# A change to a kernel

A Trainium2 kernel in raw Bass for eight cores. Each change is traced through the code before it is run; then its result is given, and at the end why.

## The inputs

From the reference program:

~~~python
D_MODEL = 1024
BATCH = 8
SEQ = 4096
DEPTH = 1
DEC_BATCH = 128
DEC_SEQ = 1
PAST_LEN = 16384
N_META = 16
MIX_WIDTH = D_MODEL
ATTN_WIDTH = MIX_WIDTH // 2
POOL_WIDTH = MIX_WIDTH - ATTN_WIDTH
HEAD_DIM = 64
N_HEADS = ATTN_WIDTH // HEAD_DIM
N_KV_HEADS = max(1, N_HEADS // 4)
GQA_GROUP = N_HEADS // N_KV_HEADS
WINDOW = 128
BLOCK = 128
SM_SCALE = HEAD_DIM ** -0.5
POOL_WINDOWS = (2, 4, 8, 16)
N_POOL_GROUPS = len(POOL_WINDOWS)
POOL_GROUP_WIDTH = POOL_WIDTH // N_POOL_GROUPS
POOL_STATE = max(POOL_WINDOWS) - 1
D_FF = ((8 * D_MODEL // 3 + 127) // 128) * 128
CONV_WIDTH = 3
CONV_STATE = CONV_WIDTH - 1
QKV_WIDTH = (N_HEADS + 2 * N_KV_HEADS) * HEAD_DIM
IN_WIDTH = QKV_WIDTH + POOL_WIDTH
RMS_EPS = 1e-6
F32 = jnp.float32
def setup_inputs(seed: int = 0) -> dict:
    key = jax.random.key(seed)
    ks = jax.random.split(key, 24)
    def nrm(k, shape, scale):
        return jax.random.normal(k, shape, F32) * scale
    def gain(k, shape):
        return 1.0 + nrm(k, shape, 0.05)
    return {
        'x_prompt': nrm(ks[0], (BATCH, SEQ, D_MODEL), 1.0),
        'x_sample': nrm(ks[1], (DEC_BATCH, DEC_SEQ, D_MODEL), 1.0),
        'cache_k': nrm(ks[2], (DEPTH, DEC_BATCH, WINDOW, N_KV_HEADS, HEAD_DIM), 1.0),
        'cache_v': nrm(ks[3], (DEPTH, DEC_BATCH, WINDOW, N_KV_HEADS, HEAD_DIM), 1.0),
        'state_pool': nrm(ks[4], (DEPTH, DEC_BATCH, POOL_STATE, POOL_WIDTH), 1.0),
        'state_conv': nrm(ks[5], (DEPTH, DEC_BATCH, CONV_STATE, 2 * D_FF), 1.0),
        'meta': nrm(ks[6], (N_META, D_MODEL), 1.0),
        'w_in': nrm(ks[7], (DEPTH, D_MODEL, IN_WIDTH), D_MODEL ** -0.5),
        'b_in': nrm(ks[8], (DEPTH, IN_WIDTH), 0.02),
        'sinks': nrm(ks[9], (DEPTH, N_HEADS), 1.0),
        'w_pool': nrm(ks[10], (DEPTH, N_POOL_GROUPS, POOL_GROUP_WIDTH, POOL_GROUP_WIDTH), POOL_GROUP_WIDTH ** -0.5),
        'pool_scale': 1.0 + nrm(ks[11], (DEPTH, POOL_WIDTH), 0.1),
        'g_attn_out': gain(ks[12], (DEPTH, ATTN_WIDTH)),
        'g_pool_out': gain(ks[13], (DEPTH, POOL_WIDTH)),
        'w_o': nrm(ks[14], (DEPTH, MIX_WIDTH, D_MODEL), MIX_WIDTH ** -0.5),
        'g_pre_mix': gain(ks[15], (DEPTH, D_MODEL)),
        'g_post_mix': gain(ks[16], (DEPTH, D_MODEL)),
        'g_pre_ffn': gain(ks[17], (DEPTH, D_MODEL)),
        'g_post_ffn': gain(ks[18], (DEPTH, D_MODEL)),
        'w_up': nrm(ks[19], (DEPTH, D_MODEL, 2 * D_FF), D_MODEL ** -0.5),
        'conv_w': nrm(ks[20], (DEPTH, CONV_WIDTH, 2 * D_FF), CONV_WIDTH ** -0.5),
        'conv_b': nrm(ks[21], (DEPTH, 2 * D_FF), 0.02),
        'w_down': nrm(ks[22], (DEPTH, D_FF, D_MODEL), D_FF ** -0.5),
    }
~~~

## The kernel

This version passes the check below. Parts that the changes do not touch are left out, as marked.

~~~python
import contextlib
import numpy as np
import concourse.bass as bass
import concourse.mybir as mybir
from concourse.bass_utils import run_bass_kernel_spmd
F32 = mybir.dt.float32
BF16 = mybir.dt.bfloat16
AF = mybir.ActivationFunctionType
ALU = mybir.AluOpType
AX = mybir.AxisListType
D = 1024
NIN = 1280
DFF = 2816
# ... lines 14 to 18 left out
HAL = 16
# ... lines 20 to 25 left out
class Banks:
    def __init__(self):
        self.freed_by = {}
    def claim(self, bank, sem, value):
        before = self.freed_by.get(bank)
        self.freed_by[bank] = (sem, value)
        return before
def build_program():
# ... lines 34 to 78 left out
    with contextlib.ExitStack() as top:
        t = Names()
        s = Names()
        def sb(stack, name, shape, dtype):
            return stack.enter_context(nc.sbuf_tensor(name, list(shape), dtype))
        def ring(stack, name, shape, dtype, n):
            return [sb(stack, "%s%d" % (name, i), shape, dtype) for i in range(n)]
        def sem(name):
            return top.enter_context(nc.semaphore(name))
        t.ps = top.enter_context(nc.psum_tensor("ps", [128, 8, 512], F32))
        t.ident_f = sb(top, "ident_f", [128, 128], F32)
# ... lines 90 to 92 left out
        t.stat = ring(top, "stat", [128, 8], F32, 8)
        W_up01 = sb(top, "W_up01", [128, 24576], BF16)
        W_in = sb(top, "W_in", [128, 8 * NIN], BF16)
# ... lines 96 to 98 left out
        t.W_in = W_in[:].rearrange("p (c n) -> p c n", c=8)
# ... lines 100 to 113 left out
        s.g_ev = sem("g_ev")
        s.g_mm = sem("g_mm")
        s.v_sb = sem("v_sb")
        s.v_mm = sem("v_mm")
# ... lines 118 to 120 left out
        s.qk = sem("qk")
        s.pt_sb = sem("pt_sb")
        s.pt_tr = sem("pt_tr")
        s.attn = sem("attn")
        s.pv = sem("pv")
# ... lines 126 to 133 stand in the diff
        s.z = sem("z")
        s.wo_mm = sem("wo_mm")
        s.d_kc = sem("d_kc")
# ... lines 137 to 159 left out
        s.u0 = sem("u0")
        s.z_mm = sem("z_mm")
        s.z0 = sem("z0")
        s.d_x = [sem("d_x0"), sem("d_x1")]
        s.a_sq = sem("a_sq")
        s.u_halo = sem("u_halo")
        s.scores = sem("scores")
        s.p_zero = sem("p_zero")
        s.sd = sem("sd")
# ... lines 169 to 174 stand in the diff
        s.g_sq = sem("g_sq")
        s.s_max = sem("s_max")
        s.s_exp = sem("s_exp")
# ... lines 178 to 181 left out
        s.a_ms = sem("a_ms")
        s.a_rstd = sem("a_rstd")
        s.rd = sem("rd")
# ... lines 185 to 191 stand in the diff
        s.d_win = [sem("d_win0"), sem("d_win1"), sem("d_win2"), sem("d_win3")]
        s.d_wo = [sem("d_wo0"), sem("d_wo1"), sem("d_wo2"), sem("d_wo3")]
        s.x_zero = sem("x_zero")
# ... lines 195 to 228 left out
        with contextlib.ExitStack() as s1:
            t.W_o = sb(s1, "W_o", [128, 8, D], BF16)
# ... lines 231 to 240 left out
            t.B = sb(s1, "B", [128, 8, 256], BF16)
# ... lines 242 to 259 left out
            t.rd = ring(s1, "rd", [128, 8], F32, 2)
            t.P = ring(s1, "P", [128, 4, 256], BF16, 2)
            t.PT = ring(s1, "PT", [128, 8, 128], BF16, 2)
            t.attn = ring(s1, "attn_sb", [128, 512], F32, 2)
            t.mix_in = ring(s1, "mix_in", [128, D], BF16, 2)
            t.mixT = sb(s1, "mixT", [128, 8, 128], BF16)
            t.z = ring(s1, "z", [128, D], F32, 2)
            t.q0T = sb(s1, "q_b0", [128, 4, 128], BF16)
            t.k0m = sb(s1, "k0m", [128, 16], BF16)
# ... lines 269 to 274 stand in the diff
            t.ws0 = sb(s1, "ws0", [128, 4, NS], F32)
            t.A0 = sb(s1, "A0", [128, 4, 32], F32)
            t.B0 = sb(s1, "B0", [128, 3, 32], F32)
# ... lines 278 to 356 left out
def bank(t, i):
    return t.ps[:, i, :]
def bank_bf(t, i):
    return t.ps[:, i, :].bitcast(BF16).rearrange("p (c t) -> p c t", c=8)
def mean_sq(e, t, s, st, out, in_, n, done):
    e.tensor_scalar(out=out, in0=in_, scalar1=1.0 / n, scalar2=EPS, op0=ALU.mult, op1=ALU.add).then_inc(done, 1)
# ... lines 363 to 378 stand in the diff
        return None, None
    return super_of(B) + 1, (B - 1) % 4
def norm_of_slot(p):
    B = ORD[p]
    return B + 8 if 0 < B <= 24 else None
def norm_after_slot(p):
    for n in range(p + 1, NSLOT):
        if norm_of_slot(n) is not None:
            return norm_of_slot(n) if norm_of_slot(p) is not None or p < 0 else None
    return None
# ... lines 389 to 397 stand in the diff
        if before:
            pe.wait_ge(before[0], before[1])
    def a_tr(a):
        pe.wait_ge(s.a_xb, a + 1)
        wait_bank(claim(TRB, s.a_xT, a + 1))
# ... lines 403 to 432 stand in the diff
        k0 = 240 if B == 0 else 0
        for g in range(2):
            wait_bank(claim(QKB[g], s.probs, 8 * p + 4 * half + 2 * g + 2))
# ... lines 436 to 448 left out
        ins.then_inc(s.qk, 1)
    def pt(p, half):
        pe.wait_ge(s.probs, 8 * p + 4 * half + 4)
        wait_bank(claim(PTB, s.pt_sb, 2 * p + half + 1))
        for n in range(8):
            ins = pe.transpose(out=bank_bf(t, PTB)[:, n, :], in_=t.P[half][:, n // 2, (n % 2) * 128:(n % 2 + 1) * 128],
                               identity=t.ident_b[:])
        ins.then_inc(s.pt_tr, 1)
    def pv(p):
        B = ORD[p]
        if B > 0:
            pe.wait_ge(s.v_sb, B)
        pe.wait_ge(s.pt_sb, 2 * p + 2)
        wait_bank(claim(PVB, s.attn, p + 1))
# ... lines 463 to 472 stand in the diff
        if B == 0:
            pe.wait_ge(s.dd0, 5)
            dd = t.dd0
        else:
            pe.wait_ge(s.dd, 4 * super_of(B))
# ... lines 478 to 504 stand in the diff
            wait_bank(claim(TRB, s.kt_sb, p + 1))
            for i in range(4):
                ins = pe.transpose(out=bank(t, TRB)[:, i * 128:(i + 1) * 128], in_=t.Kc[:, 4 * p + i, :], identity=t.ident_f[:])
            ins.then_inc(s.kt_tr, 1)
        elif p == 4:
# ... lines 510 to 512 left out
            wait_bank(claim(TRB, s.s_sb, 2))
# ... lines 514 to 517 left out
        elif p == 5:
            pe.wait_ge(s.s_sb, 2)
            wait_bank(claim(TRB, s.s_all, 1))
            pe.transpose(out=bank(t, TRB)[:, 0:128], in_=t.St[:], identity=t.ident_f[:]).then_inc(s.s_mm, 1)
# ... lines 522 to 559 left out
        ins = pe.transpose(out=bank(t, PTB)[:, i * 44:(i + 1) * 44], in_=t.cw_in[0:44, i, :], identity=t.ident_f[0:44, 0:44])
# ... lines 561 to 574 left out
    for i, c0 in enumerate((512, 0, 128, 256)):
# ... lines 576 to 580 left out
    for c in range(8):
        ins = pe.matmul(out=bank(t, 6)[:, 0:128], lhsT=t.W_in[:, c, 384:512], rhs=x0[:, c, :], start=(c == 0), stop=(c == 7))
    ins.then_inc(s.z_mm, 1)
    pe.wait_ge(s.cw_sb, 1)
    claim(PTB, s.z0, 1)
    for c in range(8):
        ins = pe.matmul(out=bank(t, PTB)[:, 0:256], lhsT=x0[:, c, :], rhs=t.W_in[:, c, 512:768], start=(c == 0), stop=(c == 7))
    ins.then_inc(s.z_mm, 1)
    claim(7, s.z0, 2)
# ... lines 590 to 596 stand in the diff
    for B in range(1, 5):
# ... lines 598 to 637 stand in the diff
        if a >= 2:
            act.wait_ge(s.a_tr, a - 1)
        act.activation(out=t.xb[a % 2][:], in_=t.x[a % 2][:], func=AF.Square, accum_out=t.ssq[a % 2][:, 0:1]).then_inc(s.a_sq, 1)
    def evacuate(sn, name):
        n = chunk_no(sn, name)
        ps = bank(t, st.ring[(sn, name)])
        act.wait_ge(s.g_mm, n + 1)
        if name == "k":
            out, bias, scale = t.kT[sn % 2][:, 128:640], t.fm[:, 4:5], 1.0
        elif name[0] == "q":
            i = int(name[1])
            out, bias, scale = t.qT[sn % 2][:, i, :], t.fmq[:, i:i + 1], 0.125
        else:
            g = int(name[1])
            act.wait_ge(s.u_halo, sn)
            out, bias, scale = t.uT[:, g, HAL:HAL + 512], t.fm[:, 6 + g:7 + g], 1.0
        act.activation(out=out, in_=ps, func=AF.Identity, bias=bias, scale=scale).then_inc(s.g_ev, 1)
    def exps(p, half, js):
        B = ORD[p]
        k0 = 240 if B == 0 else 112 if B == 1 else 0
        for j in js:
            act.wait_ge(s.scores, 4 * p + 2 * half + j + 1)
            for i in range(2):
                h = heads(half, j)[i]
# ... lines 662 to 669 stand in the diff
                               bias=t.nm[p % 2][:, h:h + 1], scale=1.0, accum_out=t.den[p % 2][:, h:h + 1]).then_inc(s.probs, 1)
    def sink_exp(p):
        act.wait_ge(s.sd, p + 1)
        act.activation(out=t.es[p % 2][:], in_=t.sd[p % 2][:], func=AF.Exp).then_inc(s.es, 1)
    def pt_evac(p):
        act.wait_ge(s.pt_tr, 2 * p + 2)
        if p > 0:
            act.wait_ge(s.pv, p)
        act.copy(out=t.PT[1][:], in_=bank_bf(t, PTB)).then_inc(s.pt_sb, 1)
    def f_sq_attn(p):
        act.wait_ge(s.attn, p + 1)
        if ORD[p] == 0:
            act.wait_ge(s.attn_s, 1)
        if p >= 2:
            act.wait_ge(s.g_tr, p - 1)
        act.activation(out=t.mix_in[p % 2][:, 0:512], in_=t.attn[p % 2][:], func=AF.Square,
                       accum_out=t.ssq[2 + p % 2][:, 0:1]).then_inc(s.f_sq, 1)
    def f_sq_pool(p):
# ... lines 688 to 703 stand in the diff
            act.copy(out=t.KT[:, p * 512:(p + 1) * 512], in_=bank(t, TRB)).then_inc(s.kt_sb, 1)
        elif p == 6:
            act.wait_ge(s.s_max, 1)
            act.activation(out=t.Pm[:], in_=t.Sall[:], func=AF.Exp, bias=t.sm[:, 2:3], scale=1.0, accum_out=t.sm[:, 3:4]).then_inc(s.s_exp, 1)
            act.activation(out=t.sm[:, 4:5], in_=t.sink_hb[:], func=AF.Exp, bias=t.sm[:, 2:3], scale=1.0).then_inc(s.s_exp, 1)
        elif p == 7:
            act.wait_ge(s.s_mm, 4)
            act.copy(out=t.PTs[:], in_=bank(t, TRB)[:, 0:128]).then_inc(s.s_pt, 1)
        elif p == 8:
            act.wait_ge(s.s_mm, 5)
            act.copy(out=t.OT[:], in_=bank(t, TRB)[:, 0:128]).then_inc(s.s_ot, 1)
# ... lines 715 to 729 left out
    for g in range(4):
        ps = bank(t, 3)[:, g * 128:(g + 1) * 128]
        act.activation(out=t.U0[:, g, 16:32], in_=ps[:, 112:128], func=AF.Identity, bias=t.fm[:, 6 + g:7 + g], scale=1.0).then_inc(s.u0, 1)
        act.activation(out=t.us0[:, g, :], in_=ps[:, 0:16], func=AF.Identity, bias=t.fm[:, 6 + g:7 + g], scale=1.0).then_inc(s.u0, 1)
    act.wait_ge(s.z_mm, 2)
    act.wait_ge(s.q0_zero, 1)
    ps = bank(t, 4)[:, 0:128]
    act.activation(out=t.kT[1][:, 0:128], in_=ps, func=AF.Identity, bias=t.fm[:, 4:5], scale=1.0).then_inc(s.k_halo, 1)
    act.activation(out=t.k0m[:], in_=ps[:, 112:128], func=AF.Identity, bias=t.fm[:, 4:5], scale=1.0)
    act.activation(out=t.k0f[:], in_=ps[:, 0:16], func=AF.Identity, bias=t.fm[:, 4:5], scale=1.0).then_inc(s.k0f, 1)
    for i in range(4):
        ps = bank(t, 6)[:, 0:128] if i == 3 else bank(t, 4)[:, 128 * (i + 1):128 * (i + 2)]
        if i == 3:
            act.wait_ge(s.z_mm, 3)
        act.activation(out=t.q0T[:, i, :], in_=ps, func=AF.Identity, bias=t.fmq[:, i:i + 1], scale=0.125)
        for g in range(2):
# ... lines 746 to 752 stand in the diff
    exps(0, 0, (0, 1))
    exps(0, 1, (0, 1))
# ... lines 755 to 786 stand in the diff
        ins.then_inc(s.dve, 1)
        dve.wait_ge(s.dve, st.dve)
    def a_mean(a):
        dve.wait_ge(s.a_sq, a + 1)
        mean_sq(dve, t, s, st, t.stat[a % 2][:, 0:1], t.ssq[a % 2][:, 0:1], D, s.a_ms)
    def a_scale(a):
        dve.wait_ge(s.a_rstd, a + 1)
        dve.tensor_scalar(out=t.xb[a % 2][:], in0=t.x[a % 2][:], scalar1=t.stat[a % 2][:, 1:2], scalar2=None,
                          op0=ALU.mult).then_inc(s.a_xb, 1)
    def a_evac(a):
# ... lines 797 to 799 left out
        else:
            sn, bi = super_of(a), (a - 1) % 4
            if sn > 2:
                dve.wait_ge(s.v_mm, 4 * (sn - 2))
# ... lines 804 to 811 stand in the diff
            step(dve.tensor_tensor(out=t.kv_out[:, 128:256], in0=ps[:, 128:256], in1=t.b_v[:], op=ALU.add))
            step(dve.tensor_tensor(out=t.kv_out[:, 0:128], in0=ps[:, 0:128], in1=t.b_k[:], op=ALU.add))
            dve.tensor_copy(out=t.v[B % 12][:], in_=t.kv_out[:, 128:256]).then_inc(s.v_sb, 1)
        else:
            dve.tensor_tensor(out=t.v[B % 12][:], in0=ps[:, 0:128], in1=t.b_v[:], op=ALU.add).then_inc(s.v_sb, 1)
    def score(p, half, j):
        B = ORD[p]
        k0 = 240 if B == 0 else 112 if B == 1 else 0
        h = heads(half, j)[0]
        dve.wait_ge(s.qk, 2 * p + half + 1)
# ... lines 822 to 824 left out
        step(dve.tensor_reduce(out=t.mx[p % 2][:, h:h + 2], in_=bank(t, QKB[j]).rearrange("p (i k) -> p i k", i=2)[:, :, k0:256],
                               axis=AX.X, op=ALU.max))
        dve.scalar_tensor_tensor(out=t.nm[p % 2][:, h:h + 2], in0=t.mx[p % 2][:, h:h + 2], scalar=-1.0, in1=t.nsink[:, h:h + 2],
                                 op0=ALU.mult, op1=ALU.min).then_inc(s.scores, 1)
# ... lines 829 to 833 left out
    def recip(p):
        dve.wait_ge(s.probs, 8 * p + 8)
        dve.wait_ge(s.es, p + 1)
        step(dve.tensor_tensor(out=t.den[p % 2][:], in0=t.den[p % 2][:], in1=t.es[p % 2][:], op=ALU.add))
        dve.reciprocal(out=t.rd[p % 2][:], in_=t.den[p % 2][:]).then_inc(s.rd, 1)
    def pt_evac(p):
        dve.wait_ge(s.pt_tr, 2 * p + 1)
        if p > 0:
            dve.wait_ge(s.pv, p)
        dve.tensor_copy(out=t.PT[0][:], in_=bank_bf(t, PTB)).then_inc(s.pt_sb, 1)
    def attn(p):
# ... lines 845 to 851 stand in the diff
        if ORD[p] == 0:
            dve.wait_ge(s.d_attns, 128)
            dve.wait_ge(s.attn, p + 1)
            dve.tensor_copy(out=t.attn[p % 2][0:NS, :], in_=t.attn0[0:NS, :]).then_inc(s.attn_s, 1)
    def diff(sn, idx):
        w = 4 * (sn - 1) + idx
        g = GROUP_ORDER[idx]
        dve.wait_ge(s.win_sum, w + 1)
        if idx == 0 and sn > 2:
            dve.wait_ge(s.pool_mm, POS[4 * (sn - 2)] + 1)
        dve.scalar_tensor_tensor(out=t.dd[sn % 2][:, g, :], in0=t.win[w % 3][:, HAL:HAL + 512], scalar=1.0 / POOL_W[g],
                                 in1=t.uT[:, g, HAL:HAL + 512], op0=ALU.mult, op1=ALU.subtract).then_inc(s.dd, 1)
# ... lines 864 to 876 stand in the diff
            dve.wait_ge(s.wo_mm, 2 * p)
        dve.tensor_copy(out=t.mixT[:], in_=bank_bf(t, TRB)).then_inc(s.mixT, 1)
    def g_mean(p):
        q = t.ssq[4 + p % 2]
        dve.wait_ge(s.g_sq, 2 * p + 2)
        step(dve.tensor_tensor(out=q[:, 2:3], in0=q[:, 0:1], in1=q[:, 1:2], op=ALU.add))
        mean_sq(dve, t, s, st, t.stat[4 + p % 2][:, 0:1], q[:, 2:3], D, s.g_ms)
    def z_out(p):
        dve.wait_ge(s.g_rstd, p + 1)
        for half in range(2):
            dve.scalar_tensor_tensor(out=t.z[p % 2][:, half * 512:(half + 1) * 512], in0=bank(t, st.ring[("wo", p, half)]),
                                     scalar=t.stat[4 + p % 2][:, 1:2], in1=t.g_post_mix_bc[:, half * 512:(half + 1) * 512],
                                     op0=ALU.mult, op1=ALU.mult).then_inc(s.z, 1)
    def sample(p):
        if p == 3:
            dve.wait_ge(s.q0z, 8)
            dve.wait_ge(s.k0f, 1)
            dve.tensor_tensor(out=t.qk0[:].rearrange("p (h b) -> p h b", b=NS), in0=t.q0z[:],
                              in1=t.k0f[:].unsqueeze(1).to_broadcast([128, 8, NS]), op=ALU.mult).then_inc(s.qk0, 1)
# ... lines 896 to 974 left out
    dve.tensor_scalar(out=t.nsink[:], in0=t.sink_bc[:], scalar1=-1.0, scalar2=None, op0=ALU.mult).then_inc(s.fm, 1)
    dve.wait_ge(s.row_tr, 2)
    dve.tensor_copy(out=t.cwb[:].rearrange("p c i -> p i c"), in_=bank(t, PTB)[:, 0:176].rearrange("p (i c) -> p i c", i=4)).then_inc(s.cw_sb, 1)
    dve.tensor_tensor(out=t.W_pool[:].rearrange("p g e -> p (g e)"), in0=t.wp_in[:], in1=t.ps_bc[:], op=ALU.mult).then_inc(s.wpool, 1)
    step(dve.tensor_copy(out=t.b_k[:], in_=t.b_kvu[:, 0:128]))
    dve.wait_ge(s.wpool, 1)
# ... lines 981 to 987 stand in the diff
    norm(6)
    norm(7)
    norm(8)
    for B in range(1, 5):
        v_evac(B)
    dve.wait_ge(s.fm, 3)
    for half in range(2):
# ... lines 995 to 1000 left out
    for g in range(4):
        dve.wait_ge(s.sum0, (1, 2, 3, 4)[g])
        src = (t.A0, t.B0, t.C0, t.E0)[g]
        step(dve.tensor_tensor(out=t.d0[:], in0=src[:, 16:32] if g == 3 else src[:, 0, 16:32], in1=t.cinv[:, g, :], op=ALU.mult))
        dve.tensor_tensor(out=t.dd0[:, g, 112:128], in0=t.d0[:], in1=t.U0[:, g, 16:32], op=ALU.subtract).then_inc(s.dd0, 1)
        dve.wait_ge(s.dd0, g + 1)
    a_mean(9)
# ... lines 1008 to 1060 stand in the diff
    return 16 * sum(2 if ORD[x] == 0 else 1 for x in range(p % 2, p + 1, 2))
def mix_pool(pool, d, t, s, st):
    def step(ins):
        st.pl += 1
        ins.then_inc(s.pl, 1)
        pool.wait_ge(s.pl, st.pl)
# ... lines 1067 to 1069 left out
    def a_pow(a):
        pool.wait_ge(s.a_ms, a + 1)
        power(t.stat[a % 2][:, 1:2], t.stat[a % 2][:, 0:1], 1, s.a_rstd)
    def f_pow(p):
        pool.wait_ge(s.f_ms, p + 1)
        power(t.stat[2 + p % 2][:, 2:4], t.stat[2 + p % 2][:, 0:2], 2, s.f_rstd)
    def g_pow(p):
        pool.wait_ge(s.g_ms, p + 1)
        power(t.stat[4 + p % 2][:, 1:2], t.stat[4 + p % 2][:, 0:1], 1, s.g_rstd)
    def store(p):
        B = ORD[p]
        z = t.z[p % 2]
        pool.wait_ge(s.z, 2 * p + 2)
        if B == 0:
            pool.wait_ge(s.d_fillb, 32)
            pool.dma_start(out=d.x1[0:NS, :], in_=z[0:NS, :], accum_op=ALU.add).then_inc(s.d_z[p % 2], 16)
            pool.dma_start(out=d.x1[112:128, :], in_=z[112:128, :], accum_op=ALU.add).then_inc(s.d_z[p % 2], 16)
        else:
            sn = super_of(B)
            pool.wait_ge(s.d_fill[sn % 2], 16 * ((sn + 1) // 2))
            pool.dma_start(out=d.y_prompt[(B - 1) * 128:B * 128, :], in_=z[:], accum_op=ALU.add).then_inc(s.d_z[p % 2], 16)
    def sums(sn, idx):
        g = GROUP_ORDER[idx]
        w = 4 * (sn - 1) + idx
        pool.wait_ge(s.g_ev, chunk_no(sn, "u%d" % g) + 1)
# ... lines 1095 to 1097 left out
        R, X = t.win[w % 3], t.win_tmp
        src = t.uT[:, g, :]
        for k in range(g + 1):
            dst = R if (g - k) % 2 == 0 else X
            lo, sh = (1, 3, 7, 15)[k], 1 << k
            ins = pool.tensor_tensor(out=dst[:, lo:528], in0=src[:, lo:528], in1=src[:, lo - sh:528 - sh], op=ALU.add)
            if k == g:
                ins.then_inc(s.win_sum, 1)
                pool.wait_ge(s.win_sum, w + 1)
            else:
# ... lines 1108 to 1114 stand in the diff
        pool.wait_ge(s.win_sum, 4 * (sn - 1))
        pool.tensor_copy(out=t.uT[:, :, 0:HAL], in_=t.uT[:, :, 512:512 + HAL]).then_inc(s.u_halo, 1)
    def load_up(q):
        j0, j1 = WUP_GROUPS[q]
        for hv in range(2):
            c0, c1 = hv * DFF + j0 * 128, hv * DFF + j1 * 128
            pool.dma_start(out=t.W_up[q][:, :, hv, :], in_=d.w_up[:, c0:c1].rearrange("(c p) n -> p c n", p=128)).then_inc(s.d_wup[q], 16)
# ... lines 1122 to 1125 left out
    pool.memset(t.P[0][:], 0.0).then_inc(s.p_zero, 1)
    pool.memset(t.P[1][:], 0.0).then_inc(s.p_zero, 1)
# ... lines 1128 to 1130 left out
    pool.wait_ge(s.u0, 8)
# ... lines 1132 to 1134 left out
    pool.tensor_tensor(out=t.B0[:, :, 3:32], in0=t.A0[:, 1:4, 3:32], in1=t.A0[:, 1:4, 1:30], op=ALU.add).then_inc(s.sum0, 1)
    pool.wait_ge(s.sum0, 2)
    pool.tensor_tensor(out=t.C0[:, :, 7:32], in0=t.B0[:, 1:3, 7:32], in1=t.B0[:, 1:3, 3:28], op=ALU.add).then_inc(s.sum0, 1)
    pool.wait_ge(s.sum0, 3)
    pool.tensor_tensor(out=t.E0[:, 15:32], in0=t.C0[:, 1, 15:32], in1=t.C0[:, 1, 7:24], op=ALU.add).then_inc(s.sum0, 1)
# ... lines 1140 to 1145 left out
    sums(1, 0)
    sums(1, 1)
    a_pow(9)
    sums(1, 2)
    for p in range(NSLOT):
        sn, bi = next_super(p)
# ... lines 1152 to 1184 stand in the diff
            pool.wait_ge(s.v_sb, 32)
            pool.dma_start(out=d.k_prompt, in_=t.kv_out[:, 0:128]).then_inc(s.out_p, 16)
# ... lines 1187 to 1194 stand in the diff
    def load_x(a):
        if a >= 2:
            sp.wait_ge(s.a_xb, a - 1)
# ... lines 1198 to 1209 left out
    sp.dma_start(out=t.ident_f[:], in_=d.c_ident).then_inc(s.d_ident, 16)
# ... lines 1211 to 1277 left out
MINI = NWIN * 4
# ... lines 1279 to 1282 left out
GV = ((0, 1), (2, 3))
# ... lines 1284 to 1294 left out
def ffn_pe(pe, t, s, st):
    claim = st.banks.claim
    for b in range(8):
        claim(b, s.bar, 5)
    def norm_tr(n):
        M = norm_rows(n)
        pe.wait_ge(s.n_xb, n + 1)
        before = claim(TR2[n % 2], s.n_xT, n + 1)
# ... lines 1303 to 1307 left out
    def up(w, j):
# ... lines 1309 to 1312 left out
        for hv in range(2):
            bk = GV[k % 2][hv]
            before = claim(bk, s.conv, 4 * k + 3 + hv)
# ... lines 1316 to 1320 left out
    def down(w, i):
        n = 4 * w + i
        M = tail_rows(n)
        for half in range(2):
            bk = tail_banks(n)[half]
            before = claim(bk, s.t_y, 2 * n + half + 1)
# ... lines 1327 to 1335 left out
    def mini_up():
        for m in range(2):
            k = NWIN * NJ + m
            for hv in range(2):
                bk = GV[k % 2][hv]
                before = claim(bk, s.m_conv, 2 * m + hv + 1)
# ... lines 1342 to 1347 left out
    def mini_down():
        pe.wait_ge(s.a_mul, NWIN * NJ + 2)
        for half in range(2):
            bk = tail_banks(MINI)[half]
            before = claim(bk, s.t_y, 2 * MINI + half + 1)
# ... lines 1353 to 1359 left out
    for w in range(NWIN):
        if w == LAST:
            for q in range(11):
                pe.wait_ge(s.d_sc, 16 * (q + 1))
                before = claim(TR2[q % 2], s.sc_sb, q + 1)
# ... lines 1365 to 1385 left out
    for q in range(11):
        before = claim(TR2[q % 2], s.tm_sb, q + 1)
# ... lines 1388 to 1395 left out
def ffn_act(act, t, s):
    def norm_sq(n):
        M = norm_rows(n)
# ... lines 1399 to 1401 left out
        act.activation(out=t.xb2[0:M, :], in_=t.x1_in[0:M, n % 2, :], func=AF.Square,
                       accum_out=t.ssq2[n % 4][0:M, 0:1]).then_inc(s.n_sq, 1)
# ... lines 1404 to 1417 left out
    def tail_sq(n):
        M = tail_rows(n)
        if n >= 2:
            act.wait_ge(s.d_y[n % 2], 16 * (n // 2))
        for half in range(2):
# ... lines 1423 to 1457 left out
def ffn_dve(dve, t, s, st):
    def norm_scale(n):
        M = norm_rows(n)
# ... lines 1461 to 1465 left out
    def norm_evac(n):
        M = norm_rows(n)
# ... lines 1468 to 1482 left out
    def tail(n):
        M = tail_rows(n)
# ... lines 1485 to 1492 left out
        for half in range(2):
# ... lines 1494 to 1496 left out
    def mini_conv(m, hv):
        ch = hv * NJ + 11 * m
        P = mini_bank(t, m, hv)
        S = t.sc_sb2[:, ch:ch + 11, :].rearrange("p j (b i) -> p j i b", i=2)
        C = t.cc[m][hv][:, 0:352].rearrange("p (j n) -> p j n", j=11)
        X = t.tap_m[:]
        def weight(i, n):
            return t.cwb[:, ch:ch + 11, i].unsqueeze(2).to_broadcast([128, 11, n])
        def step(ins):
            st.dve += 1
            ins.then_inc(s.dve, 1)
            dve.wait_ge(s.dve, st.dve)
        dve.wait_ge(s.m_up, 2 * m + hv + 1)
        dve.wait_ge(s.a_mul, NWIN * NJ - 1 + m)
        step(dve.tensor_tensor(out=C, in0=P[:, :, 2:MCOLS], in1=weight(2, 32), op=ALU.mult))
# ... lines 1512 to 1554 left out
def ffn_pool(pool, d, t, s, st):
    def norm_power(n):
        M = norm_rows(n)
# ... lines 1558 to 1560 left out
    def tail_power(n):
        M = tail_rows(n)
# ... lines 1563 to 1565 left out
    def store(n):
        M = tail_rows(n)
        y = t.ytmp[n % 2]
        pool.wait_ge(s.t_y, 2 * n + 2)
        if n == MINI:
            pool.wait_ge(s.d_ys, 16)
            pool.dma_start(out=d.y_prompt[SEQ - 16:SEQ, :], in_=y[0:16, :], accum_op=ALU.add).then_inc(s.d_y[n % 2], 16)
            pool.dma_start(out=d.y_sample, in_=y[16:32, :], accum_op=ALU.add).then_inc(s.d_y[n % 2], 16)
        else:
            if n % 4 == 3:
                pool.wait_ge(s.n_xb, MINI + 1 if n == MINI - 1 else n + 2)
            r = WOUT * (n // 4) + 128 * (n % 4)
            pool.dma_start(out=d.y_prompt[r:r + M, :], in_=y[0:M, :], accum_op=ALU.add).then_inc(s.d_y[n % 2], 16)
# ... lines 1579 to 1587 left out
    for hv in range(2):
        c0, c1 = hv * DFF + j0 * 128, hv * DFF + j1 * 128
# ... lines 1590 to 1622 left out
def ffn_sp(sp, d, t, s, st):
    def load_norm(n):
        if n >= 2:
            sp.wait_ge(s.n_xb, n - 1)
        M = norm_rows(n)
# ... lines 1628 to 1691 left out
def kernel(x_prompt, x_sample, cache_k, cache_v, state_pool, state_conv, meta,
# ... lines 1693 to 1726 left out
    R = res.results
# ... lines 1728 to 1738 left out
    return tuple(np.ascontiguousarray(o, dtype=np.float32) for o in outs)
~~~

## The check

Each version is built for the chip and then run in the instruction-level simulator with its race detector on. The run must end, and the outputs must be finite and agree with the reference within bounds. A version can fail by a data race, a semaphore race, a deadlock, NaN or inf, wrong values, a read of memory that it has not written, or a refusal by the build. The simulator fills memory that was never written with NaN and refuses most reads of bytes that still belong to an earlier tile.

## Change 1, to the kernel above

~~~diff
--- before.py
+++ after.py
@@ -126,8 +126,9 @@
         s.dd0 = sem("dd0")
         s.dd = sem("dd")
         s.wpool = sem("wpool")
-        s.mix_in = sem("mix_in")
+        s.mix_p = sem("mix_p")
         s.pool_mm = sem("pool_mm")
+        s.mix_a = sem("mix_a")
         s.mixT = sem("mixT")
         s.g_tr = sem("g_tr")
         s.wo_ready = sem("wo_ready")
@@ -169,6 +170,7 @@
         s.es = sem("es")
         s.attn_s = sem("attn_s")
         s.f_sq = sem("f_sq")
+        s.f_rstd = sem("f_rstd")
         s.d_hb = sem("d_hb")
         s.d_new = sem("d_new")
         s.d_z = [sem("d_z0"), sem("d_z1")]
@@ -185,7 +187,6 @@
         s.d_attns = sem("d_attns")
         s.win_sum = sem("win_sum")
         s.f_ms = sem("f_ms")
-        s.f_rstd = sem("f_rstd")
         s.g_ms = sem("g_ms")
         s.g_rstd = sem("g_rstd")
         s.d_sbias = sem("d_sbias")
@@ -269,6 +270,7 @@
             t.k0f = sb(s1, "k0f", [128, 16], F32)
             t.q0z = sb(s1, "q0z", [128, 8, NS], F32)
             t.qk0 = sb(s1, "qk0", [128, 128], F32)
+            t.meta_rows = sb(s1, "meta_rows", [128, 1], F32)
             t.v0 = sb(s1, "v_b0", [128, 128], BF16)
             t.U0 = sb(s1, "U0", [128, 4, 32], F32)
             t.us0 = sb(s1, "us0", [128, 4, NS], F32)
@@ -363,16 +365,21 @@
 ORD = list(range(1, 13)) + [0] + list(range(13, 33))
 POS = {B: p for p, B in enumerate(ORD)}
 NSLOT = len(ORD)
-CHUNKS = ("k", "q0", "q1", "q2", "q3", "u3", "u2", "u1", "u0")
-PARTS = (("k", "q0", "q1"), ("q2", "q3", "u3"), ("u2", "u1", "u0"))
+FIRST_CHUNKS = ("k", "q0", "q1", "q2", "q3", "u3", "u2", "u1", "u0")
+CHUNKS = ("k", "q0", "q1", "u3", "u2", "u1", "u0", "q2", "q3")
+PARTS = ((("k",), ("q0",), ("q1",)), (("u3",), ("u2",), ("u1",)), (("u0",), ("v1",), ("q2",)), (("q3",), ("v2", "v3"), ("v4",)))
 GROUP_ORDER = (3, 2, 1, 0)
 TRB, PTB, PVB = 0, 5, 6
 QKB = (3, 4)
 RING = (1, 2, 7)
+WOB = (1, 2)
+PARTB = (2, PTB, 7)
 def super_of(B):
     return (B - 1) // 4 + 1
 def chunk_no(s, name):
-    return 9 * (s - 1) + CHUNKS.index(name)
+    return 9 * (s - 1) + (FIRST_CHUNKS if s == 1 else CHUNKS).index(name)
+def v_column(B):
+    return 128 if B > 4 and (B - 1) % 4 == 2 else 0
 def next_super(p):
     B = ORD[p]
     if B == 0 or super_of(B) == 8:
@@ -389,9 +396,13 @@
 def heads(half, j):
     return (4 * j + 2 * half, 4 * j + 2 * half + 1)
 def ring_bank(st, key, sem, value):
-    bk = RING[len(st.ring) % 3]
+    return take_bank(st, key, RING[len(st.ring) % 3], sem, value)
+def take_bank(st, key, bk, sem, value):
     st.ring[key] = bk
     return bk, st.banks.claim(bk, sem, value)
+def parts_of(p):
+    sn, bi = next_super(p)
+    return (sn, ((), (), ())) if sn is None else (sn, PARTS[bi])
 def mix_pe(pe, t, s, st):
     claim = st.banks.claim
     def wait_bank(before):
@@ -403,30 +414,35 @@
         for c in range(8):
             ins = pe.transpose(out=bank_bf(t, TRB)[:, c, :], in_=t.xb[a % 2][:, c * 128:(c + 1) * 128], identity=t.ident_b[:])
         ins.then_inc(s.a_tr, 1)
-    def project(sn, name):
+    def project(sn, name, bk=None):
         c0 = {"k": 512}.get(name) if name == "k" else 128 * int(name[1]) + (768 if name[0] == "u" else 0)
         n = chunk_no(sn, name)
         pe.wait_ge(s.a_xT, 4 * sn + 1)
-        bk, before = ring_bank(st, (sn, name), s.g_ev, n + 1)
+        bk, before = ring_bank(st, (sn, name), s.g_ev, n + 1) if bk is None else take_bank(st, (sn, name), bk, s.g_ev, n + 1)
         wait_bank(before)
         for c in range(8):
             ins = pe.matmul(out=bank(t, bk), lhsT=t.W_in[:, c, c0:c0 + 128], rhs=t.xT[sn % 2][:, c, :], start=(c == 0), stop=(c == 7))
         ins.then_inc(s.g_mm, 1)
-    def values(B):
+    def values(B, bk=None):
         sn, bi = super_of(B), (B - 1) % 4
         pe.wait_ge(s.a_xT, B + 1)
-        bk, before = ring_bank(st, ("v", B), s.v_sb, B)
-        wait_bank(before)
+        if bi == 2 and B > 4:
+            st.ring[("v", B)] = bk
+            claim(bk, s.v_sb, B)
+        else:
+            bk, before = ring_bank(st, ("v", B), s.v_sb, B) if bk is None else take_bank(st, ("v", B), bk, s.v_sb, B)
+            wait_bank(before)
         c0, c1 = (512, 768) if B == 32 else (640, 768)
+        v0 = v_column(B)
         for c in range(8):
-            ins = pe.matmul(out=bank(t, bk)[:, 0:c1 - c0], lhsT=t.xT[sn % 2][:, c, bi * 128:(bi + 1) * 128], rhs=t.W_in[:, c, c0:c1],
+            ins = pe.matmul(out=bank(t, bk)[:, v0:v0 + c1 - c0], lhsT=t.xT[sn % 2][:, c, bi * 128:(bi + 1) * 128], rhs=t.W_in[:, c, c0:c1],
                             start=(c == 0), stop=(c == 7))
         ins.then_inc(s.v_mm, 1)
     def qk(p, half):
         B = ORD[p]
         if B > 0:
             sn, bi = super_of(B), (B - 1) % 4
-            pe.wait_ge(s.g_ev, 9 * (sn - 1) + 5)
+            pe.wait_ge(s.g_ev, chunk_no(sn, ("q1", "q3")[half]) + 1)
             pe.wait_ge(s.k_halo, sn)
         if p == 0:
             pe.wait_ge(s.d_bias, 16)
@@ -463,10 +479,10 @@
         for half in range(2):
             for n in range(4):
                 h = heads(half, n // 2)[n % 2]
-                for kb in range(2):
+                for kb in (1,) if B == 0 else (0, 1):
                     v = t.v0 if B == 0 or B + kb == 1 else t.v[(B - 1 + kb) % 12]
                     ins = pe.matmul(out=bank(t, PVB)[:, h * 64:(h + 1) * 64], lhsT=t.PT[half][:, 2 * n + kb, :],
-                                    rhs=v[:, (h // 4) * 64:(h // 4 + 1) * 64], start=(kb == 0), stop=(kb == 1))
+                                    rhs=v[:, (h // 4) * 64:(h // 4 + 1) * 64], start=(kb == 0 or B == 0), stop=(kb == 1))
         ins.then_inc(s.pv, 1)
     def pool_mm(p):
         B = ORD[p]
@@ -478,27 +494,28 @@
             dd = t.dd[super_of(B) % 2][:, :, ((B - 1) % 4) * 128:((B - 1) % 4 + 1) * 128]
         if p == 0:
             pe.wait_ge(s.wpool, 1)
-        wait_bank(claim(PVB, s.mix_in, 2 * p + 2))
+        wait_bank(claim(PVB, s.mix_p, p + 1))
         for g in range(4):
             ins = pe.matmul(out=bank(t, PVB)[:, g * 128:(g + 1) * 128], lhsT=dd[:, g, :], rhs=t.W_pool[:, g, :], start=True, stop=True)
         ins.then_inc(s.pool_mm, 1)
     def e_tr(p):
-        pe.wait_ge(s.mix_in, 2 * p + 2)
+        pe.wait_ge(s.mix_a, p + 1)
+        pe.wait_ge(s.mix_p, p + 1)
         wait_bank(claim(TRB, s.mixT, p + 1))
         for c in range(8):
             ins = pe.transpose(out=bank_bf(t, TRB)[:, c, :], in_=t.mix_in[p % 2][:, c * 128:(c + 1) * 128], identity=t.ident_b[:])
         ins.then_inc(s.g_tr, 1)
-    def wo(p):
-        pe.wait_ge(s.mixT, p + 1)
-        if p == 0:
+    def wo(p, half):
+        if half == 0:
+            pe.wait_ge(s.mixT, p + 1)
+        if p == 0 and half == 0:
             pe.wait_ge(s.wo_ready, 8)
-        for half in range(2):
-            bk, before = ring_bank(st, ("wo", p, half), s.z, 2 * p + half + 1)
-            wait_bank(before)
-            for c in range(8):
-                ins = pe.matmul(out=bank(t, bk), lhsT=t.mixT[:, c, :], rhs=t.W_o[:, c, half * 512:(half + 1) * 512],
-                                start=(c == 0), stop=(c == 7))
-            ins.then_inc(s.wo_mm, 1)
+        bk, before = take_bank(st, ("wo", p, half), WOB[half], s.z, 2 * p + half + 1)
+        wait_bank(before)
+        for c in range(8):
+            ins = pe.matmul(out=bank(t, bk), lhsT=t.mixT[:, c, :], rhs=t.W_o[:, c, half * 512:(half + 1) * 512],
+                            start=(c == 0), stop=(c == 7))
+        ins.then_inc(s.wo_mm, 1)
     def sample(p):
         if p < 4:
             pe.wait_ge(s.d_kc, 16)
@@ -590,7 +607,7 @@
     for c in range(8):
         ins = pe.matmul(out=bank(t, 7), lhsT=x0[:, c, :], rhs=t.W_in[:, c, 768:1280], start=(c == 0), stop=(c == 7))
     ins.then_inc(s.z_mm, 1)
-    for i, name in enumerate(CHUNKS):
+    for i, name in enumerate(FIRST_CHUNKS):
         project(1, name)
         if i % 2 == 1:
             a_tr(5 + i // 2)
@@ -598,40 +615,36 @@
         values(B)
     qk(0, 0)
     qk(0, 1)
+    qk(1, 0)
     for p in range(NSLOT):
-        sn, bi = next_super(p)
-        parts = ((), (), ())
-        if sn is not None:
-            if bi < 3:
-                parts = tuple((name,) for name in PARTS[bi])
-            else:
-                parts = ((4 * sn - 3, 4 * sn - 2), (4 * sn - 1,), (4 * sn,))
+        sn, parts = parts_of(p)
         def part(i):
             for x in parts[i]:
-                if bi < 3:
-                    project(sn, x)
+                if x[0] == "v":
+                    values(4 * (sn - 1) + int(x[1]), PARTB[i])
                 else:
-                    values(x)
-        if p + 1 < NSLOT:
-            qk(p + 1, 0)
+                    project(sn, x, PARTB[i])
         pt(p, 0)
         part(0)
         pt(p, 1)
-        part(1)
+        if p > 0:
+            wo(p - 1, 0)
+        pv(p)
+        sample(p)
+        if p > 0:
+            wo(p - 1, 1)
         if p + 1 < NSLOT:
             qk(p + 1, 1)
-        if p > 0:
-            e_tr(p - 1)
-        pv(p)
-        if p > 0:
-            wo(p - 1)
+        pool_mm(p)
+        part(1)
         if norm_of_slot(p) is not None:
             a_tr(norm_of_slot(p))
         part(2)
-        pool_mm(p)
-        sample(p)
-    e_tr(NSLOT - 1)
-    wo(NSLOT - 1)
+        if p + 2 < NSLOT:
+            qk(p + 2, 0)
+        e_tr(p)
+    wo(NSLOT - 1, 0)
+    wo(NSLOT - 1, 1)
 def mix_act(act, d, t, s, st):
     def a_sq(a):
         act.wait_ge(s.d_x[a % 2], 16 * (a // 2 + 1 + (a % 2 == 0)))
@@ -662,8 +675,6 @@
                 n = 2 * j + i
                 if p > 0 and j == 0 and i == 0:
                     act.wait_ge(s.pt_tr, 2 * (p - 1) + half + 1)
-                if B == 0 and j == 0 and i == 0:
-                    act.wait_ge(s.p_zero, 2 + half + 1)
                 if p == 0 and j == 0 and i == 0:
                     act.wait_ge(s.p_zero, half + 1)
                 act.activation(out=t.P[half][:, n, k0:256], in_=bank(t, QKB[j])[:, i * 256 + k0:(i + 1) * 256], func=AF.Exp,
@@ -688,16 +699,19 @@
         act.wait_ge(s.pool_mm, p + 1)
         act.activation(out=t.mix_in[p % 2][:, 512:1024], in_=bank(t, PVB), func=AF.Square,
                        accum_out=t.ssq[2 + p % 2][:, 1:2]).then_inc(s.f_sq, 1)
-    def g_sq(p):
-        if p == 1:
+    def mix_in_pool(p):
+        act.wait_ge(s.f_rstd, p + 1)
+        act.activation(out=t.mix_in[p % 2][:, 512:1024], in_=bank(t, PVB), func=AF.Copy,
+                       scale=t.stat[2 + p % 2][:, 3:4]).then_inc(s.mix_p, 1)
+    def g_sq(p, half):
+        if p == 1 and half == 0:
             act.wait_ge(s.d_hb, 128)
             act.wait_ge(s.d_new, 48)
-        if p >= 2:
+        if p >= 2 and half == 0:
             act.wait_ge(s.d_z[p % 2], z_dmas(p - 2))
-        for half in range(2):
-            act.wait_ge(s.wo_mm, 2 * p + half + 1)
-            act.activation(out=t.z[p % 2][:, half * 512:(half + 1) * 512], in_=bank(t, st.ring[("wo", p, half)]), func=AF.Square,
-                           accum_out=t.ssq[4 + p % 2][:, half:half + 1]).then_inc(s.g_sq, 1)
+        act.wait_ge(s.wo_mm, 2 * p + half + 1)
+        act.activation(out=t.z[p % 2][:, half * 512:(half + 1) * 512], in_=bank(t, st.ring[("wo", p, half)]), func=AF.Square,
+                       accum_out=t.ssq[4 + p % 2][:, half:half + 1]).then_inc(s.g_sq, 1)
     def sample(p):
         if p < 4:
             act.wait_ge(s.kt_tr, p + 1)
@@ -746,7 +760,7 @@
             gs = slice(64 * g, 64 * g + 64)
             act.activation(out=t.q0z[gs, 4 * g + i, :], in_=ps[gs, 0:16], func=AF.Identity, bias=t.fm[gs, i:i + 1],
                            scale=1.0).then_inc(s.q0z, 1)
-    for i, name in enumerate(CHUNKS):
+    for i, name in enumerate(FIRST_CHUNKS):
         evacuate(1, name)
         if i % 2 == 1:
             a_sq(5 + i // 2)
@@ -755,32 +769,32 @@
     sink_exp(0)
     a_sq(9)
     for p in range(NSLOT):
-        sn, bi = next_super(p)
-        names = PARTS[bi] if sn is not None and bi < 3 else ()
+        sn, parts = parts_of(p)
+        def part(i):
+            for x in parts[i]:
+                if x[0] != "v":
+                    evacuate(sn, x)
+        if p + 1 < NSLOT:
+            exps(p + 1, 0, (0, 1))
+        pt_evac(p)
+        part(0)
         if p > 0:
-            f_sq_pool(p - 1)
-        if p + 1 < NSLOT:
-            exps(p + 1, 0, (0,))
-        if names:
-            evacuate(sn, names[0])
-        pt_evac(p)
-        if p + 1 < NSLOT:
-            exps(p + 1, 0, (1,))
-        if names:
-            evacuate(sn, names[1])
+            g_sq(p - 1, 0)
+        if norm_after_slot(p) is not None:
+            a_sq(norm_after_slot(p))
+        sample(p)
+        f_sq_attn(p)
+        if p > 0:
+            g_sq(p - 1, 1)
+        f_sq_pool(p)
         if p + 1 < NSLOT:
             exps(p + 1, 1, (0, 1))
             sink_exp(p + 1)
-        f_sq_attn(p)
-        if p > 0:
-            g_sq(p - 1)
-        if norm_after_slot(p) is not None:
-            a_sq(norm_after_slot(p))
-        if names:
-            evacuate(sn, names[2])
-        sample(p)
-    f_sq_pool(NSLOT - 1)
-    g_sq(NSLOT - 1)
+        part(1)
+        mix_in_pool(p)
+        part(2)
+    g_sq(NSLOT - 1, 0)
+    g_sq(NSLOT - 1, 1)
 def mix_dve(dve, t, s, st):
     def step(ins):
         st.dve += 1
@@ -804,8 +818,8 @@
             out = t.xT[sn % 2][:, :, bi * 128:(bi + 1) * 128]
         dve.tensor_copy(out=out, in_=bank_bf(t, TRB)).then_inc(s.a_xT, 1)
     def v_evac(B):
-        dve.wait_ge(s.v_mm, B)
-        ps = bank(t, st.ring[("v", B)])
+        dve.wait_ge(s.v_mm, B + 1 if B > 4 and (B - 1) % 4 == 1 else B)
+        ps = bank(t, st.ring[("v", B)])[:, v_column(B):]
         if B > 12:
             dve.wait_ge(s.pv, POS[B - 11] + 1)
         if B == 32:
@@ -845,7 +859,7 @@
         dve.wait_ge(s.pv, p + 1)
         dve.wait_ge(s.rd, p + 1)
         if p >= 2:
-            dve.wait_ge(s.mix_in, 2 * (p - 1))
+            dve.wait_ge(s.mix_a, p - 1)
         dve.tensor_tensor(out=t.attn[p % 2][:].rearrange("p (h e) -> p h e", h=8),
                           in0=bank(t, PVB).rearrange("p (h e) -> p h e", h=8),
                           in1=t.rd[p % 2][:].unsqueeze(2).to_broadcast([128, 8, 64]), op=ALU.mult).then_inc(s.attn, 1)
@@ -864,13 +878,10 @@
     def f_mean(p):
         dve.wait_ge(s.f_sq, 2 * p + 2)
         mean_sq(dve, t, s, st, t.stat[2 + p % 2][:, 0:2], t.ssq[2 + p % 2][:, 0:2], 512, s.f_ms)
-    def mix_in(p):
-        m = t.mix_in[p % 2]
+    def mix_in_attn(p):
         dve.wait_ge(s.f_rstd, p + 1)
-        dve.tensor_scalar(out=m[:, 0:512], in0=t.attn[p % 2][:], scalar1=t.stat[2 + p % 2][:, 2:3], scalar2=None,
-                          op0=ALU.mult).then_inc(s.mix_in, 1)
-        dve.tensor_scalar(out=m[:, 512:1024], in0=bank(t, PVB), scalar1=t.stat[2 + p % 2][:, 3:4], scalar2=None,
-                          op0=ALU.mult).then_inc(s.mix_in, 1)
+        dve.tensor_scalar(out=t.mix_in[p % 2][:, 0:512], in0=t.attn[p % 2][:], scalar1=t.stat[2 + p % 2][:, 2:3], scalar2=None,
+                          op0=ALU.mult).then_inc(s.mix_a, 1)
     def mixT(p):
         dve.wait_ge(s.g_tr, p + 1)
         if p > 0:
@@ -981,7 +992,8 @@
     dve.wait_ge(s.z_mm, 4)
     dve.tensor_tensor(out=t.z0[:, 0:256], in0=bank(t, PTB)[:, 0:256], in1=t.b_kvu[:, 0:256], op=ALU.add).then_inc(s.z0, 1)
     dve.wait_ge(s.z0, 1)
-    dve.tensor_copy(out=t.v0[:], in_=t.z0[:, 128:256])
+    step(dve.tensor_reduce(out=t.meta_rows[:], in_=t.ident_f[:, 112:128], axis=AX.X, op=ALU.add))
+    dve.tensor_scalar(out=t.v0[:], in0=t.z0[:, 128:256], scalar1=t.meta_rows[:], scalar2=None, op0=ALU.mult)
     dve.wait_ge(s.z_mm, 5)
     dve.tensor_tensor(out=t.z0[:, 256:768], in0=bank(t, 7), in1=t.b_kvu[:, 256:768], op=ALU.add).then_inc(s.z0, 1)
     norm(5)
@@ -1008,53 +1020,51 @@
     diff(1, 0)
     diff(1, 1)
     for p in range(NSLOT):
-        sn, bi = next_super(p)
+        sn, parts = parts_of(p)
         B = ORD[p]
-        nxt = p + 1 < NSLOT
-        recip(p)
-        if p >= 2:
-            z_out(p - 2)
-        if p > 0:
-            f_mean(p - 1)
-        pt_evac(p)
-        if nxt:
+        bi = (B - 1) % 4 if B > 0 else None
+        def part(i):
+            for x in parts[i]:
+                if x[0] == "v":
+                    v_evac(4 * (sn - 1) + int(x[1]))
+        if p + 1 < NSLOT:
             score(p + 1, 0, 0)
             score(p + 1, 0, 1)
+        pt_evac(p)
+        if p > 0:
+            mixT(p - 1)
         if norm_of_slot(p) is not None:
             a_scale(norm_of_slot(p))
+        recip(p)
+        if p == 0:
+            diff(1, 2)
+        if bi == 0:
+            diff(super_of(B), 3)
+        attn(p)
+        sample(p)
+        if sn is not None and bi == 2:
+            diff(sn, 0)
+        if sn is not None and bi == 3:
+            diff(sn, 1)
+            diff(sn, 2)
         if p > 0:
-            mix_in(p - 1)
-        if nxt:
+            g_mean(p - 1)
+        if p + 1 < NSLOT:
             score(p + 1, 1, 0)
-        if p > 0:
-            mixT(p - 1)
-        if nxt:
             score(p + 1, 1, 1)
             sink_diff(p + 1)
-        if sn is not None and bi == 3:
-            for x in range(4 * sn - 3, 4 * sn):
-                v_evac(x)
-        attn(p)
-        if B > 0 and (B - 1) % 4 == 0:
-            diff(super_of(B), 2)
-            diff(super_of(B), 3)
-        if sn is not None and bi == 3:
-            diff(sn, 0)
+        f_mean(p)
+        if p > 0:
+            z_out(p - 1)
+        mix_in_attn(p)
+        part(1)
         if norm_of_slot(p) is not None:
             a_evac(norm_of_slot(p))
-        if sn is not None and bi == 3:
-            v_evac(4 * sn)
-            diff(sn, 1)
         if norm_after_slot(p) is not None:
             a_mean(norm_after_slot(p))
-        if p > 0:
-            g_mean(p - 1)
-        sample(p)
+        part(2)
     last = NSLOT - 1
-    f_mean(last)
-    mix_in(last)
     mixT(last)
-    z_out(last - 1)
     g_mean(last)
     z_out(last)
 def z_dmas(p):
@@ -1108,7 +1118,7 @@
                 step(ins)
             src = dst
     def halos(sn):
-        pool.wait_ge(s.g_ev, chunk_no(sn - 1, "u0") + 1)
+        pool.wait_ge(s.g_ev, 9 * (sn - 1))
         pool.wait_ge(s.qk, 2 * (POS[4 * sn - 7] + 1))
         pool.tensor_copy(out=t.kT[sn % 2][:, 0:128], in_=t.kT[(sn - 1) % 2][:, 512:640]).then_inc(s.k_halo, 1)
         pool.wait_ge(s.dd, 4 * (sn - 1))
@@ -1152,33 +1162,30 @@
         B = ORD[p]
         if p == 0:
             sums(1, 3)
-        if p >= 2:
-            store(p - 2)
         if p > 0:
-            f_pow(p - 1)
-        if B > 0 and (B - 1) % 4 == 0 and super_of(B) > 1:
-            sums(super_of(B), 3)
-        if sn is not None and bi == 3:
-            sums(sn, 0)
-            sums(sn, 1)
-            sums(sn, 2)
-        if p == 13:
-            pool.wait_ge(s.attn_s, 1)
-        if 13 <= p < 15:
-            load_up(p - 13)
+            g_pow(p - 1)
+        f_pow(p)
+        if p > 0:
+            store(p - 1)
+        if norm_after_slot(p) is not None:
+            a_pow(norm_after_slot(p))
+        if sn is not None:
+            if bi == 0:
+                halos(sn)
+            elif bi == 1:
+                sums(sn, 0)
+            elif bi == 2:
+                sums(sn, 1)
+                sums(sn, 2)
+            else:
+                sums(sn, 3)
+        if 12 <= p < 14:
+            if p == 12:
+                pool.wait_ge(s.attn_s, 1)
+            load_up(p - 12)
         if B == 29:
             pool.wait_ge(s.v_mm, 32)
             load_up(2)
-        if p == POS[0] - 1:
-            for half in range(2):
-                pool.wait_ge(s.pt_tr, 2 * p + half + 1)
-                pool.memset(t.P[half][:], 0.0).then_inc(s.p_zero, 1)
-        if norm_after_slot(p) is not None:
-            a_pow(norm_after_slot(p))
-        if p > 0:
-            g_pow(p - 1)
-        if sn is not None and bi == 0:
-            halos(sn)
         if p == POS[30]:
             pool.wait_ge(s.pp_sb, 1)
             pool.dma_start(out=d.pool_prompt, in_=t.pp_sb[0:15, :]).then_inc(s.out_p, 16)
@@ -1187,8 +1194,6 @@
             pool.dma_start(out=d.v_prompt, in_=t.kv_out[:, 128:256]).then_inc(s.out_p, 16)
             st.out_p += 3
     last = NSLOT - 1
-    f_pow(last)
-    store(last - 1)
     g_pow(last)
     store(last)
 def mix_sp(sp, d, t, s, st):
~~~

### Trace

1. Hunks in order.
- Semaphores: `mix_in` splits into `mix_p` and `mix_a`; `f_rstd` moves.
- SBUF: new `meta_rows` [128,1] F32.
- Tables: `FIRST_CHUNKS`, a new `CHUNKS` order, `PARTS`, `WOB`, `PARTB`, `v_column`, `take_bank`, `parts_of`.
- PE: `project` and `values` take fixed banks 2, 5, 7. v2 and v3 share bank 5. `qk` waits per half. `pv` skips kb=0 for B=0. `wo` runs per half on banks 1 and 2. Slots are reordered, with `qk(p+2,0)` issued ahead.
- ACT: the second `p_zero` wait goes, `mix_in_pool` arrives, `g_sq` runs per half, slots are reordered.
- DVE: `v_evac` waits and columns, `mix_in_attn`, `v0` masked, slots are reordered.
- Pool: `halos` wait, slots are reordered, the P memset is removed, `load_up` goes to p=12 and 13.

2. Chunk numbering. For sn>1, `CHUNKS` is k,q0,q1,u3,u2,u1,u0,q2,q3. Walking `PARTS` over bi=0..3 gives k,q0,q1 | u3,u2,u1 | u0,(v1),q2 | q3,(v2,v3),(v4). Both PE and ACT walk the same parts, so `g_mm` and `g_ev` equal `chunk_no`+1 at each chunk. The v order 1,2,3,4 holds for `v_mm` and `v_sb`. The count closes.

3. Does `qk` half 0 read a q chunk not yet evacuated? `q0z[gs, 4 * g + i]` shows that chunk i holds heads i and 4+i. `heads(0,j)` gives 0,1,4,5, so chunks q0,q1; half 1 gives q2,q3. `chunk_no(sn, ("q1", "q3")[half]) + 1` is 9(sn-1)+3 or +9, and k precedes q1. For sn=1 it is 3 and 5. It is covered.

4. Early `qk(p+2,0)`. The PE sequence is (0,0),(0,1),(1,0), then (1,1),(2,0),..., so `s.qk` stays 2p+half+1. At bi=2 it reaches the next super's first block: q1 was evacuated at bi=0, and `halos` ran on Pool at bi=0. At bi=3, `qk(p+1,1)` needs q3, projected in `part(0)` of the same slot and evacuated by ACT before its next blocking item. Banks 3 and 4 wait on `probs` of the previous half, from ACT's `exps`, which precede it. No cycle.

5. Overwrite of kT and qT: is `kT[sn%2]` still read when k is evacuated? PE issues `project(sn,"k")` after every `qk` of super sn-2, and the Trainium skill states that matmuls complete in program order, so `g_mm` covers them. The copy `halos(sn-1)` was awaited by the `qk` of its first block through `k_halo`, which also precedes. Closed.

6. v2 and v3 in bank 5, B=6 and 7. v2 waits for the bank, writes columns 0:128. v3 claims without waiting and writes 128:256; its `start` clears bits of the bank, not data, as the Trainium skill's PSUM page says, and v2 is complete. Could DVE read v2 while PE writes v3? `v_evac(6)` waits `v_mm` 7, `v_evac(7)` waits 7. The next `pt` waits `v_sb` 7. B=32 has v_column 0 and 256 columns, on bank 7. No collision.

7. Banks 1, 2, 5, 7. In slot p: `part(0)` on bank 2 waits z 2(p-2)+2, produced by `z_out(p-2)` in DVE slot p-1. `wo(p-1,1)` on bank 2 waits `part(0)`'s evacuation, which ACT reaches after `pt_evac(p)`, whose `pt(p,1)` PE issued earlier. `wo(p-1,0)` on bank 1 waits z of p-2. `part(1)` on bank 5 waits `pt_sb` 2p+2. All but v3's on bank 5 are claims that PE waits for, so each of these is ordered by its releaser.

8. Bank 6, `PVB`. `pv(p)` waits `mix_p` p; `pool_mm(p)` waits attn p+1; ACT squares it and then scales it, incrementing `mix_p` last. DVE no longer reads the pool half. `mix_in[p%2]`: `f_sq_attn` waits `g_tr` p-1, hence `e_tr(p-2)`; `f_rstd` p+1 follows both squares, so the rewrites by `mix_in_attn` and `mix_in_pool` are ordered. `e_tr` waits both counters. `AF.Copy` takes a [128,1] F32 scale; the Trainium skill lists per-partition pointer scale and a PSUM input as ACTIVATE operands.

9. Removed memset for B=0. Could stale `P[:, n, 0:240]` spoil slot 12? kb=0 is skipped with `start=(kb == 0 or B == 0)`, so kb=1 starts the group. Columns 128:240 hold finite probabilities of block 12, against `v0` rows 0..111. `meta_rows` sums `ident_f[:, 112:128]`: 1 on partitions 112..127, else 0, so those rows are zero and the product is zero. For B=1, P[0:112] remains zero from the initial memset, and rows 112..127 stay intact. `ident_f` is a DMA result; DVE has waited `row_tr` 2 by then, and PE's transposes under it used `ident_f`. The reduce is stepped before the scalar read. The mask holds.

10. Pool filter. `sums(sn,0)` at bi=1, 1 and 2 at bi=2, 3 at bi=3; `diff(sn,0)` at bi=2, 1 and 2 at bi=3, 3 at the next bi=0. Each diff finds its sum. win slots: w=7 reuses the slot of w=4, whose diff(2,0) ran a slot earlier; the wait line in `sums` is left out, but no cycle follows. `halos(sn)` waits dd 4(sn-1), given by diff(sn-1,3) in the same slot; g_ev 9(sn-1) is the whole previous super. Slot 0: sums(1,3), diff(1,2), diff(1,3), then `pool_mm(0)` with dd 4. Slot 12 has no next super, and diff(4,3) comes at p=13.

11. Deadlock in a middle slot. DVE: score(p+1,0), pt_evac, mixT(p-1), recip, attn, g_mean(p-1), score(p+1,1), f_mean(p), z_out(p-1), mix_in_attn. Pool: g_pow(p-1), f_pow(p), store(p-1), a_pow. ACT: f_sq_attn, g_sq(p-1,1), f_sq_pool, exps(p+1,1), mix_in_pool. g_mean waits `wo(p-1,1)`, before `qk(p+1,1)`; f_mean waits `pool_mm(p)`, after it; `qk(p+2,0)` waits exps(p+1,1). Every edge points back. `sample(p)` sits after pv on PE, before f_sq_attn on ACT, and after attn on DVE; attn needs neither later ACT work nor later PE work. In the last slot `e_tr` is in the loop and both `wo` halves follow it, with mixT, g_mean and z_out.

12. Two-deep rings. `score(p+1,0)` overwrites nm of p-1; `qk(p+1,0)` waited probs 8p+8. `exps(p+1,0)` overwrites den of p-1 after a score issued behind recip(p-1). z: `d_z` awaited at half 0. `load_up(0)` at p=12 follows f_pow(12) and `attn_s`, the same conditions as before. The xT rewrite waits `v_mm` 4(sn-2), and v4 is the last projection of a super.

13. Weighing: one more semaphore and one small tile are modest growth whose totals cannot be formed. The riskiest new access is the shared bank 5 for v2 and v3, closed by `dve.wait_ge(s.v_mm, B + 1 ...)`; next is stale P under B=0, closed by the masked `v0`. No fault was met, so the forecast is that this version should pass, with residual doubt over the unprinted SP and sample lines.

Verdict before the run: it passes the check (chance of passing: 79 in 100).

### Result

The version passed the check. It also gave the right result on a Trainium2 chip.

## Why change 1 passed

A near version failed with a data race:

~~~text
PsumBankConflict: PSUM bank conflict (core 0): DVE READ(ps) and the earlier PE WRITE(ps) both use PSUM bank 5, partitions 0-31, and nothing orders them: the earlier instruction is PE instruction #681 and engine DVE is only synchronized with PE instructions through #673.
Prior Instruction I-907 :  PE Matmult out=[dt.float32@ps_set+2688:[[4096, 128], [1, 128]]] in=[dt.bfloat16@W_in_set+9600:[[10240, 128], [1, 128]], dt.bfloat16@xT0_set+3840:[[4096, 128], [1, 128]]] start_tensor_calc=False stop_tensor_calc=True tile_size=(128, 128) tile_position=(0, 0)  update:S[v_mm]++1
[cut]
~~~

From that version to this one:

~~~diff
--- before.py
+++ after.py
@@ -819,5 +819,5 @@
         dve.tensor_copy(out=out, in_=bank_bf(t, TRB)).then_inc(s.a_xT, 1)
     def v_evac(B):
-        dve.wait_ge(s.v_mm, B)
+        dve.wait_ge(s.v_mm, B + 1 if B > 4 and (B - 1) % 4 == 1 else B)
         ps = bank(t, st.ring[("v", B)])[:, v_column(B):]
         if B > 12:
~~~

The version holds; its easiest place to break is PSUM bank 5. In the slot where `("v2", "v3")` is `part(1)`, `values` puts two blocks side by side in one bank. The second call does `claim(bk, s.v_sb, B)` and never waits for the first block's evacuation. DVE could therefore read columns 0:128 while PE writes 128:256.

What prevents it is `dve.wait_ge(s.v_mm, B + 1 if B > 4 and (B - 1) % 4 == 1 else B)`. For B=6 it waits for 7, so both matmul groups are complete before the first read. The next `pt` on the bank waits for `v_sb` 7.

The near version waited only for B. Its message fits: offset 2688 is bank 5, column 128. The `xT0` offset 3840 is 7*512+256, and `xT0` is an even super, so the write is the last matmul of v3, B=7 in the first such super. DVE was synchronized through #673, eight matmuls before #681, which is the end of v2. Waiting for `v_mm` 6 leaves DVE exactly there, so the reader is `v_evac(6)`; `v_evac(7)` waits for #681 itself.

The deciding rule is the one that the message reports: two engines may not use one bank and quadrant at once, even in disjoint columns. The chip run passed; the near version on a chip is not run.

The trace in hindsight. Step 6 decided it: "`v_evac(6)` waits `v_mm` 7" is the very line that separates the two versions. Step 4 is false around B=0: "At bi=2 it reaches the next super's first block". For B=11 the slot is 10, and slot 12 holds B=0, so there p+2 is not a first block; super 4's first block, B=13, is at slot 13. Its next claim, "At bi=3, `qk(p+1,1)` needs q3", misses the same slot: at p=11, p+1 holds B=0, and `qk` skips that wait for B=0. Both conclusions survive. The other recounted numbers hold. Steps 9, 10 and 11 lean partly on left-out lines: how `row_tr` follows `ident_f`, the wait in `sums`, and parts of `sample`. The pass settles the doubt of step 13 for this program.

To carry over. When a change puts two matmul groups in one PSUM bank and the second skips the bank's release wait, check that the first group's reader waits for the second group's completion, not only its own; disjoint columns do not separate engines.
